# A change to a kernel

A Trainium2 kernel in raw Bass. Each change is traced through the code before it is run; then its result is given, and at the end why.

## The inputs

From the reference program:

~~~python
D_MODEL = 1024
BATCH = 1
SEQ = 256
DEPTH = 2
N_A_LAYERS = DEPTH // 2
N_B_LAYERS = DEPTH - N_A_LAYERS
RMS_EPS = 1e-6
RET_HEADS = D_MODEL // 256
RET_QK_DIM = D_MODEL // RET_HEADS
RET_V_DIM = 2 * D_MODEL // RET_HEADS
RET_IN_WIDTH = 6 * D_MODEL
RET_CHUNK = 128
RET_ROT_BASE = 10000.0
GN_EPS = 1e-6
ATT_HEADS = 16
ATT_HEAD_DIM = D_MODEL // ATT_HEADS
DIL_GROUPS = ((128, 1), (512, 4), (2048, 16))
N_GROUPS = 3
ATT_BLOCK = 128
ROPE_THETA = 500000.0
ROPE_DIMS = ATT_HEAD_DIM // 4
Q_WIDTH = N_GROUPS * ATT_HEADS * ATT_HEAD_DIM
D_FF = 2816
CONV_WIDTH = 3
CTX_LEN = 256
GRID_W = 64
FN_GROUPS = 4
FN_GROUP_DIM = 128
FN_WIDTH = FN_GROUPS * FN_GROUP_DIM
DA_HEADS = 4
DA_HEAD_DIM = 64
DA_V_DIM = 2 * DA_HEAD_DIM
DA_QK_WIDTH = DA_HEADS * 2 * DA_HEAD_DIM
DA_V_WIDTH = DA_HEADS * DA_V_DIM
DA_Q_BLOCK = 128
NA_HEADS = 8
NA_HEAD_DIM = 64
NA_WIDTH = NA_HEADS * NA_HEAD_DIM
NA_ROWS = 8
NA_COLS = 16
NA_Q_BLOCK_W = 16
NA_K_BLOCK_W = 32
ROPE_THETA_2 = 10000.0
def setup_inputs(seed=0):
    out = dict(first_inputs(seed))
    for name, value in second_inputs(seed + 1).items():
        if name != "x":
            out[name + "_2"] = value
    return out
def setup_inputs(seed=0):
    import zlib
    import numpy as np
    out = dict(_drawn_inputs(seed))
    spreads = {}
    factors = {'ret_gn_gain': 2.711,
     'kv_norm': 3.669,
     'norm_ffn_post': 3.246,
     'ffn_conv_b': 3.187,
     'b_ada_2': 3.881,
     'g_mix_2': 8.0,
     'g_ffn_2': 8.0,
     'b_gate_2': 8.0,
     'lam_2': 8.0,
     'subln_g_2': 23.468,
     'rpb_2': 8.0,
     'conv_b_2': 8.0,
     'g_final_2': 8.172}
    for name, (base, spread) in spreads.items():
        noise = np.random.default_rng([zlib.crc32(name.encode()), seed]).standard_normal(out[name].shape)
        drawn = base * np.exp(spread * noise) if base else spread * noise
        out[name] = __import__('jax').numpy.asarray(drawn.astype(out[name].dtype))
    for name, factor in factors.items():
        out[name] = (out[name] * factor).astype(out[name].dtype)
    return out
~~~

## The kernel

This version passes the check below. Parts that the changes do not touch are left out, as marked.

~~~python
import math
from contextlib import ExitStack
import numpy as np
import concourse.bass as bass
from concourse import mybir
F32 = mybir.dt.float32
F32R = mybir.dt.float32r
ALU = mybir.AluOpType
ACT = mybir.ActivationFunctionType
AX = mybir.AxisListType
P = 128
TOK = 256
NT = TOK // P
D = 1024
KD = D // P
BANK = 512
# ... lines 17 to 21 left out
DEPTH = 2
RET_HEADS, RET_DK, RET_DV = 4, 256, 512
GROUPS, ATT_HEADS, HD = 3, 16, 64
# ... lines 25 to 27 left out
NA_HEADS = 8
GRID_W, NA_ROWS, NA_COLS = 64, 8, 16
ROWS = TOK // GRID_W
RPB_H, RPB_R = (2 * NA_ROWS - 1) * (2 * NA_COLS - 1), 2 * NA_COLS - 1
# ... lines 32 to 40 left out
    base, at = {}, 0
# ... lines 42 to 46 left out
    at, where = 0, {}
# ... lines 48 to 62 left out
DFT_FEATURES = NT * TOK
TAB2_W = DFT_FEATURES + 3 * P + 2 * NT * HD + GRID_W
# ... lines 65 to 118 left out
    def __init__(self, name, sem, step=1):
        self.name, self.sem, self.step, self.count = name, sem, step, {}
        self.counted = False
    def begin(self, do):
        self.do, self.n, self.reached = do, 0, {}
        self.units = self.rounded = self.fills = 0
        self.tail = None
    def mark(self, *events):
        self.n += self.step
        if not self.counted:
            for event in events:
                self.count[event] = self.n
        return self.sem, self.step
# ... lines 132 to 134 left out
    def at(self, event):
        return self.sem, (self.count[event] if self.counted else self.count.get(event, 0))
    def last(self):
        return self.sem, self.n
    def wait_ge(self, sem, value):
        if self.reached.get(id(sem), 0) < value:
            self.reached[id(sem)] = value
            self.do.wait_ge(sem, value)
# ... lines 143 to 160 left out
class Joined:
    def __init__(self, first, n, rest):
        self.first, self.n, self.rest = first, n, rest
    def tile(self, k, t):
        return self.first.tile(k, t) if k < self.n else self.rest.tile(k - self.n, t)
class Kernel:
# ... lines 167 to 169 left out
    def __init__(self, nc, ctx, dram):
        self.nc, self.dram = nc, dram
# ... lines 172 to 175 left out
        def two_views(name, width, here=(F32R, "r"), over=(F32, "f")):
            at = -(-nc.sbuf_base // 32) * 32
            first = sb(f"{name}_{here[1]}", width, here[0])
# ... lines 179 to 185 left out
        sb("aT", 2 * KD * TOK)
        self.row = sb("gain_row", D)[:, :]
        self.tab_r, self.tab = two_views("tables", max(TAB1_W, TAB2_W))
# ... lines 189 to 193 left out
        self.aT, self.aT_x = [Split(self.aT_two[:, 0, :, s, :], self.aT_two[:, 1, :, s, :]) for s in range(2)]
# ... lines 195 to 204 left out
        self.mod = sb("mod_cols", DEPTH * 48 * 2)[:, :].rearrange("p (l m s) -> p l m s", l=DEPTH, s=2)
        self.stat = sb("stats", 128)
        self.psum = ctx.enter_context(nc.psum_tensor("acc", [P, N_BANKS, BANK], F32))
        self.pe, self.act, self.dve, self.pool = [Front(n, sem(f"{n}_done")) for n in ("pe", "act", "dve", "pool")]
        self.sp = Front("sp", sem("sp_done"))
# ... lines 210 to 216 stand in the diff
        self.free_banks, self.tenant, self.kept = list(range(N_BANKS)), {}, ()
    def at_r(self, offset, width):
        return self.arena_r[:, offset:offset + width]
    def at(self, offset, width):
        return self.arena[:, offset:offset + width]
# ... lines 222 to 227 left out
    def small(self, key, n=1):
        if key not in self.smalls:
# ... lines 230 to 247 left out
    def ps(self, key):
        b, n = self.place[key]
        if n == 1:
            return self.psum[:, b, :]
        return self.psum[:, b:b + 2, :].rearrange("p b n -> p (b n)")
def pe_bank(K, pe, key, n=1, bank=None):
# ... lines 254 to 262 left out
    K.place[key] = (bank, n)
    for b in range(bank, bank + n):
        before = ("free", K.tenant.get(b))
        if before in K.act.count:
            pe.wait_ge(*K.act.at(before))
        if before in K.dve.count:
            pe.wait_ge(*K.dve.at(before))
        K.tenant[b] = key
# ... lines 271 to 274 left out
def keep_banks(K, *banks):
    K.free_banks += list(K.kept)
    for b in banks:
        K.free_banks.remove(b)
    K.kept = banks
def sp_weights(K, sp):
    for i, unit in enumerate(K.order):
        if i >= K.SLOTS:
            sp.wait_ge(*K.pe.at(("unit", i - K.SLOTS)))
        sp.do.dma_start(K.ring_raw[:, K.slot(i)], K.dram["weights"][unit]).then_inc(K.unit_in[i % K.SLOTS], 16)
# ... lines 285 to 301 left out
def act_unit(K, act, n=1, ahead=None):
# ... lines 303 to 306 left out
def dve_unit(K, dve, n=1, ahead=None):
# ... lines 308 to 323 left out
    pe.do.matmul(out, a.hi, b.hi, start=start, stop=False)
    pe.do.matmul(out, a.hi, b.lo, start=False, stop=False)
# ... lines 326 to 328 left out
def pe_project(K, pe, s, x, n_k, chunks, ready, behind=None, early=False, between=None, banks=(None, None)):
    for c, units in enumerate(chunks):
        keys = [(s, c, t) for t in range(NT)]
        out = [pe_bank(K, pe, key, 1, bank) for key, bank in zip(keys, banks)]
        for u, unit in enumerate(units):
            i, w = pe_unit(K, pe, unit)
            k_here = min(4, n_k - 4 * u)
            for k in range(k_here):
                kk = 4 * u + k
                pe.wait_ge(*ready(kk))
                for t in range(NT):
                    events = []
                    if kk == n_k - 1:
                        events.append(("full", keys[t]))
                    if k == k_here - 1 and t == NT - 1:
                        events.append(("unit", i))
                    pe_products(pe, out[t], x.tile(kk, t), w[:, k * BANK:(k + 1) * BANK], kk == 0, kk == n_k - 1, events)
                if between and k % 2:
                    between(2 * u + k // 2)
            if early and u == 0 and behind:
                behind(c)
        if behind and not early:
            behind(c)
        for key in keys:
            give_bank(K, key)
def pe_wide(K, pe, s, x, n_k, base, ready, behind=None, first=None, between=None):
# ... lines 355 to 357 left out
    for span in spans:
# ... lines 359 to 362 left out
        for at, (n, k, t) in enumerate(steps):
            i, w = held[n]
            kk = 2 * span[n] + k
            if between and len(span) > 1 and 2 * at == len(steps):
                between()
            pe.wait_ge(*ready(kk))
# ... lines 369 to 382 left out
def pe_turn(K, pe, s, n_k, tile, ready, by_class=False):
    for n, k0 in enumerate(range(0, n_k, 2)):
        key = (s, "T", n)
        ps = pe_bank(K, pe, key)
# ... lines 387 to 401 left out
def act_turn(K, act, s, n_k, out, free=(), scale=None, shift=None, first=0):
# ... lines 403 to 405 left out
        key, hi = (s, "T", n), pair(out.hi, k0)
        act.wait_ge(*K.pe.at(("full", key)))
        ps = K.ps(key)
# ... lines 409 to 427 left out
def dve_turn(K, dve, s, n_k, out, free=(), scale=None, shift=None, first=0):
    for x in free:
        dve.wait_ge(*x)
    for n, k0 in list(enumerate(range(0, n_k, 2)))[first:]:
        key, hi, lo = (s, "T", n), pair(out.hi, k0), pair(out.lo, k0)
        ps = K.ps(key) if key in K.place else None
        if shift is not None:
            full = K.at(norm_at(s) + 2048 + (n % 2) * 2 * TOK, 2 * TOK)
            if n % 2:
# ... lines 437 to 440 left out
                dve.do.tensor_scalar(full[:, HALVES[0]], ps[:, HALVES[0]], scale(k0), shift(k0), ALU.mult,
                                     ALU.add).then_inc(*dve.mark())
                dve.do.tensor_scalar(full[:, HALVES[1]], ps[:, HALVES[1]], scale(k0 + 1), shift(k0 + 1), ALU.mult,
                                     ALU.add).then_inc(*dve.mark((s, "full", n), ("free", key)))
# ... lines 445 to 456 left out
EPSILONS = (D * EPS, EPS, P * SUBLN_EPS)
def dve_root(K, dve, key, n=1):
# ... lines 459 to 462 left out
def act_root(K, act, key, total, eps, ready):
# ... lines 464 to 466 left out
    act.do.activation(K.small((key, "root"), n), total, ACT.Sqrt,
                      bias=K.eps[:, EPSILONS.index(eps):EPSILONS.index(eps) + 1]).then_inc(*act.mark((key, "root")))
# ... lines 469 to 474 left out
def normed(K, s=None):
    return K.at(norm_at(s), NT * D).rearrange("p (t d) -> p t d", t=NT)
def dve_norm(K, dve, s, src, ready, free):
# ... lines 478 to 481 left out
    dve.do.tensor_tensor_reduce(out=xn[:, 0, :], in0=src[:, 0, :], in1=src[:, 0, :], scale=1.0, scalar=0.0, op0=ALU.mult,
                                op1=ALU.add, accum_out=K.small((s, "total", 0))).then_inc(*dve.mark((s, "square", 0)))
# ... lines 484 to 498 left out
def pe_norm_turn(K, pe, s, n_s=None):
    xn = normed(K, s)
    pe_turn(K, pe, n_s or s, KD, lambda t, k: xn[:, t, k * P:(k + 1) * P], lambda t: [K.dve.at((s, "xn", t))], s == "n_dil")
def lo_ready(K, s):
    return lambda k: K.dve.at((s, "lo", k // 2))
def everyone(K, event):
    return [K.pe.at(event), K.act.at(event), K.dve.at(event), K.pool.at(event)]
def pool_row(K, pool, s, src):
    pool.wait_for_all(K, (s, "start"))
    pool.do.dma_start(K.row, src.unsqueeze(0).to_broadcast([P, D])).then_inc(*K.dma["row"].mark((s, "row")))
ADA_GROUPS = 3
def act_cond(K, act):
    act.wait_ge(*K.dma["cols"].at("cols"))
    act.do.activation(K.cond, K.col("cond", 0, 16), ACT.Silu).then_inc(*act.mark("cond"))
def pe_fill(K, pe, count=1):
# ... lines 514 to 516 left out
        key = ("ada", group)
        ps = K.ps(key) if k else pe_bank(K, pe, key)
# ... lines 519 to 528 left out
def act_fill(K, act, count=1, ahead=None):
    act_unit(K, act, count, ahead)
    act.fills += count
def dve_fill(K, dve, count=1, ahead=None):
    for _ in range(count):
# ... lines 534 to 536 left out
        if k == KD - 1:
# ... lines 538 to 540 left out
            if ("kept", group - 1) in K.dma["kept"].count:
                dve.wait_ge(*K.dma["kept"].at(("kept", group - 1)))
# ... lines 543 to 550 left out
    key = ("ada_T", group)
    ps = pe_bank(K, pe, key)
# ... lines 553 to 558 left out
def dve_tail(K, dve):
# ... lines 560 to 563 left out
    key = ("ada_T", group)
    d = K.mod[:, l, 16 * g:16 * g + 16, :]
    dve.wait_ge(*K.pe.at(("full", key)))
    bias = K.col("b_ada", 48 * l + 16 * g, 16).rearrange("p (c j) -> p j c", j=4).unsqueeze(3).to_broadcast([P, 4, 4, 2])
    dve.do.tensor_tensor(d.rearrange("p (c j) s -> p j c s", j=4), K.ps(key)[:, 0:32].rearrange("p (j c s) -> p j c s", c=4, s=2),
                         bias, ALU.add).then_inc(*dve.mark(("free", key), ("mod", l, 2 * g), ("mod", l, 2 * g + 1)))
    if g != 1:
# ... lines 571 to 574 left out
        dve.do.scalar_tensor_tensor(d, d, 1.0, gain, ALU.add, ALU.mult).then_inc(*dve.mark(("mod", l, part)))
# ... lines 576 to 585 left out
def act_add_normed(K, act, s, t, scratch, free):
# ... lines 587 to 590 left out
        key = (s, "w", t, c)
# ... lines 592 to 595 left out
    act.do.activation(K.small((s, "total", t)), sums[:, 0:1], ACT.Identity, bias=sums[:, 1:2]).then_inc(*act.mark((s, "total", t)))
    act_root(K, act, (s, "post", t), K.small((s, "total", t)), D * EPS, act.last())
def dve_add_normed(K, dve, s, t, scratch):
# ... lines 599 to 601 left out
    dve.wait_ge(*K.dma["row"].at((s, "row")))
    for c in range(2):
        key, y = (s, "w", t, c), scratch[:, D + c * BANK:D + (c + 1) * BANK]
# ... lines 605 to 608 left out
        dve.do.scalar_tensor_tensor(xo, y, math.sqrt(D), xo, ALU.mult, ALU.add).then_inc(*dve.mark((s, "x", t)))
def act_own_norm(K, act, s, n, src, t, free):
# ... lines 611 to 618 left out
    act.do.activation(K.small(((n, t), "root")), total, ACT.Sqrt, scale=1 / D,
                      bias=K.small((n, "rest", t))).then_inc(*act.mark(((n, t), "root")))
def dve_own_norm(K, dve, s, n, src, t, free, gain=None):
# ... lines 622 to 626 left out
    dve.do.tensor_tensor_reduce(out=xn[:, t, right], in0=src[:, t, right], in1=src[:, t, right], scale=1 / D, scalar=EPS,
                                op0=ALU.mult, op1=ALU.add, accum_out=K.small((n, "rest", t))).then_inc(*dve.mark(((n, t), "rest")))
# ... lines 629 to 648 left out
    for key in keys:
# ... lines 650 to 654 left out
def pe_close_own(K, pe, s, n, x, n_k, base, ready, behind=None):
    pe_wide(K, pe, s, x, n_k, base, ready, behind)
    for t in range(NT):
        for key in wide_keys(s, t):
# ... lines 659 to 665 left out
        for key in wide_keys(s, t):
# ... lines 667 to 670 left out
def act_wide_units(K, act, s, n_k, behind=None, first=None, ahead=None):
# ... lines 672 to 679 left out
def dve_wide_units(K, dve, s, n_k, behind=None, first=None, ahead=None):
# ... lines 681 to 689 left out
def act_follow_own(K, act, s, n, src, scale, shift=None, columns=()):
# ... lines 691 to 693 left out
def dve_follow_own(K, dve, s, n, src, scale, shift=None, columns=()):
# ... lines 695 to 706 left out
def pe_ffn_up(K, pe, s, base, ready, behind):
    for j in range(FF_PAIRS):
        keys = [(s, "up", j, side) for side in range(2)]
        out = [pe_bank(K, pe, key) for key in keys]
        for u in range(2):
            i, w = pe_unit(K, pe, base + 2 * j + u)
            for k in range(4):
                kk = 4 * u + k
# ... lines 715 to 723 left out
        for key in keys:
            give_bank(K, key)
        behind(j)
def act_ffn_up(K, act, s, n_conv, tap, bias, weight, function, behind):
    act.wait_for_all(K, (s, "start"))
    for j in range(FF_PAIRS):
# ... lines 730 to 735 left out
        for f in range(2 * n_conv):
            key = (s, "up", j, f // 2)
            act.wait_ge(*K.pe.at(("full", key)))
            act.do.activation(cb[:, f * TOK:(f + 1) * TOK], K.ps(key)[:, (f % 2) * TOK:(f % 2 + 1) * TOK], ACT.Identity,
                              bias=bias(ff_tile(f, j)), scale=weight(tap, ff_tile(f, j))).then_inc(*act.mark((s, "tap", j, f // 2)))
# ... lines 741 to 780 left out
        key = (s, "up", j, 1)
# ... lines 782 to 809 left out
def pe_close_other(K, pe, s, n, x, n_k, base, ready, first=None):
# ... lines 811 to 813 left out
    def between():
# ... lines 815 to 818 left out
        for key in wide_keys(s, t):
# ... lines 820 to 822 left out
def act_ffn1(K, act, l, n, follow):
    s = f"ffn1_{l}"
    act.here((s, "start"))
    bias, weight = conv1(K, l)
# ... lines 827 to 872 left out
def act_close_other(K, act, s, n, n_k, follow, add, first=None):
# ... lines 874 to 884 left out
def dve_close_other(K, dve, s, n, n_k, follow, add, first=None):
# ... lines 886 to 918 left out
    ps = pe_bank(K, pe, key)
# ... lines 920 to 924 left out
def act_flip_chunk(K, act, key, dst, event, scale=1.0):
# ... lines 926 to 940 left out
        key = (s, "scores", h)
        ps = pe_bank(K, pe, key)
# ... lines 943 to 1048 left out
        key = (s, "scores", h)
# ... lines 1050 to 1055 left out
        key = (s, "values", h, t)
# ... lines 1057 to 1100 left out
GEMM_BANKS, O_BANKS = (4, 5), (6, 7)
# ... lines 1102 to 1116 left out
    at = DIL_WIDTH * (2 * (n % 2) + x)
    return (K.hc_flat, K.tab, K.row)[n // 2][:, at:at + DIL_WIDTH]
def dil_mask(K, t):
    at = DIL_MASK + DIL_WIDTH * t
# ... lines 1121 to 1152 left out
        ps = [pe_bank(K, pe, key) for key in keys]
        pe.wait_ge(*K.act.at((s, "k", 5, 1)))
        for g, (at, width) in enumerate(zip(DIL_AT, DIL_WIDTHS)):
# ... lines 1156 to 1162 left out
        for key in keys:
# ... lines 1164 to 1175 left out
        key = (s, "o", p // 2)
        ps = pe_bank(K, pe, key) if i % 4 == 0 else K.ps(key)
# ... lines 1178 to 1273 left out
def dve_dilated(K, dve, a, n, follow):
    s = "dil"
    dve.here((s, "start"))
    def rotate(name, c):
        for t in range(NT):
# ... lines 1279 to 1293 left out
            dve.do.tensor_tensor(o[:, :, hf:2 * hf], ta[:, :, hf:2 * hf], tb[:, :, 0:hf],
                                 ALU.add).then_inc(*dve.mark((s, name, "rot", c, t)))
# ... lines 1296 to 1347 left out
def pool_dilated(K, pool):
# ... lines 1349 to 1352 left out
    pool.do.dma_start(K.row, K.dram["norm_mix_post"][1].unsqueeze(0).to_broadcast([P, D])).then_inc(*K.dma["row"].mark((s, "row")))
# ... lines 1354 to 1358 left out
BIAS = 17408
ACC = 14336
GATE_BIAS = 2048
RPB_SPAN = (ROWS - 1) * RPB_R + GRID_W
# ... lines 1363 to 1374 left out
class Attention:
# ... lines 1376 to 1378 left out
        self.diff = kind == "diff"
        self.first, self.heads = (1, DA_HEADS) if self.diff else (4, NA_HEADS)
# ... lines 1381 to 1399 left out
    def near_e(self, K, i, x=None):
# ... lines 1401 to 1403 left out
    def bias(self, K, p, x):
        return K.at(NEAR_BIAS + 1024 * (p % 2) + 512 * x, 512)
    def raw_bias(self, K, h):
        at = TAB2_W + h * RPB_SPAN
# ... lines 1408 to 1416 left out
def in_unit(l, c):
    base, _ = unit_base()
    return [base[f"in_{l}"] + 2 * c, base[f"in_{l}"] + 2 * c + 1]
def pe_fourier(K, pe, s):
    u = tokens(K, BIAS)
    pe.wait_ge(*K.dma["tab2"].at("tab2"))
    pe.wait_ge(*K.act.at((s, "u", 1)))
    for g in range(4):
        key = (s, "dft", g)
        ps = pe_bank(K, pe, key)
# ... lines 1427 to 1440 left out
        key = (s, "dft2", g)
        ps = pe_bank(K, pe, key)
# ... lines 1443 to 1451 left out
def pe_diff_step(K, pe, A, i):
    s, n_kt, last = A.s, A.width // P, len(A.items)
    def scores(n):
        t, h = A.items[n]
        keys = [(s, "scores", n, m) for m in range(2)]
        ps = [pe_bank(K, pe, key) for key in keys]
        pe.wait_ge(*K.act.at((s, "q", 1)))
        for j, (kk, _) in enumerate(A.keys):
            for m in range(2):
                rows = slice(HD * m, HD * (m + 1))
                ins = pe.do.matmul(ps[m][:, j * TOK:(j + 1) * TOK], A.q[rows, h, t * P:(t + 1) * P], kk[rows, h, :],
                                   start=j == 0, stop=j == len(A.keys) - 1)
                if j == len(A.keys) - 1:
                    ins.then_inc(*pe.mark(("full", keys[m])))
        for key in keys:
            give_bank(K, key)
    def turn(n):
        key = (s, "turn", n)
        ps = pe_bank(K, pe, key)
        pe.wait_ge(*K.dve.at((s, "weights", n)))
        for j in range(n_kt):
            ins = pe.do.transpose(ps[:, j * P:(j + 1) * P], A.e(K, n, 0)[:, j * P:(j + 1) * P], K.ident)
        ins.then_inc(*pe.mark(("full", key)))
        give_bank(K, key)
    def values(n):
        t, h = A.items[n]
        key = (s, "o", t)
        ps = pe_bank(K, pe, key, 1, O_BANKS[t]) if h == 0 else K.ps(key)
        pe.wait_ge(*K.act.at((s, "pT", n)))
        pe.wait_ge(*K.act.at((s, "v", 1)))
        for j in range(n_kt):
            vv = A.keys[j // NT][1][:, j % NT, h * P:(h + 1) * P]
            ins = pe.do.matmul(ps[:, h * P:(h + 1) * P], A.pT(K, n)[:, j * P:(j + 1) * P], vv, start=j == 0, stop=j == n_kt - 1)
        ins.then_inc(*pe.mark(("full", key), (s, "values", n)))
    if i < last:
        scores(i)
    if 0 <= i - 2 < last:
        turn(i - 2)
    if 0 <= i - 3 < last:
        values(i - 3)
# ... lines 1492 to 1502 left out
        n, key = i - 2, (s, "turn", i - 2)
# ... lines 1504 to 1507 left out
def dve_diff_step(K, dve, A, i):
    s, last = A.s, len(A.items)
    def combine(n):
# ... lines 1511 to 1516 left out
        dve.do.scalar_tensor_tensor(e0, e0, r[:, 0:1], e1, ALU.mult, ALU.add).then_inc(*dve.mark((s, "weights", n)))
# ... lines 1518 to 1523 left out
    def output(n):
# ... lines 1525 to 1527 left out
        key, o, sq = (s, "o", t), A.out(K, t), K.at(DA_SQUARES + 512 * t, BANK)
# ... lines 1529 to 1533 left out
        dve.do.tensor_reduce(K.sums[:, t * DA_HEADS:(t + 1) * DA_HEADS], sq.rearrange("p (h d) -> p h d", d=P), AX.X,
                             ALU.add).then_inc(*dve.mark((s, "sums", t)))
# ... lines 1536 to 1556 left out
        key = (s, "turn", n)
        ps = pe_bank(K, pe, key, 2 * w // BANK)
# ... lines 1559 to 1567 left out
        key = (s, "o", p // 2)
        ps = pe_bank(K, pe, key, 1, O_BANKS[p // 2]) if (t, p % 2) == (0, 0) else K.ps(key)
# ... lines 1570 to 1581 left out
        key = (s, "scores", n)
        ps = pe_bank(K, pe, key, 2)
        pe.wait_ge(*K.act.at((s, "q", 1)))
        for j, (kk, _) in enumerate(A.keys):
# ... lines 1586 to 1602 left out
        key = (s, "turn", i - 2)
# ... lines 1604 to 1611 left out
        key, low = (s, "scores", i), K.small((s, "low", i), 2)
# ... lines 1613 to 1621 left out
def dve_near_step(K, dve, A, i):
# ... lines 1623 to 1638 left out
    if i < last:
        p, t = A.items[i]
        key, low = (s, "scores", i), K.small((s, "low", i), 2)
        dve.wait_ge(*K.pe.at(("full", key)))
        for x in range(2):
            ps = K.ps(key)[:, BANK * x:BANK * x + w]
            if A.biased:
                if i >= 4:
                    dve.wait_ge(*K.pe.at((s, "values", i - 4)))
                dve.wait_ge(*K.pool.at((s, "bias", i)))
# ... lines 1649 to 1653 left out
def pool_near(K, pool, A):
# ... lines 1655 to 1658 left out
    pool.wait_ge(*K.dma["tab2"].at("tab2"))
    for n, (p, t) in enumerate(A.items):
        if n % 4 == 0:
            pool.wait_ge(*K.dma["rpb"].at((s, "raw", t)))
# ... lines 1663 to 1668 left out
        for x in range(2):
            if n < 2:
                pool.do.memset(A.bias(K, p, x)[:, TOK:2 * TOK], 0.0).then_inc(*pool.mark())
            dst = A.bias(K, p, x)
# ... lines 1673 to 1675 left out
            pool.do.tensor_tensor(turned, mask, rows, ALU.subtract).then_inc(*pool.mark((s, "bias", n)))
# ... lines 1677 to 1679 left out
def pool_raw_bias(K, pool, A, t):
    dst = K.tab[:, TAB2_W:TAB2_W + NA_HEADS * RPB_SPAN].rearrange("p (h s) -> p h s", s=RPB_SPAN)
    for rr in range(P // GRID_W):
        qr = t * (P // GRID_W) + rr
        src = bass.AP(tensor=K.dram["rpb"].tensor,
                      offset=A.l * NA_HEADS * RPB_H + RPB_H - 1 - (NA_ROWS - 1 - qr) * RPB_R - (NA_COLS - 1) - (RPB_SPAN - 1),
                      ap=[[1, GRID_W], [RPB_H, NA_HEADS], [1, RPB_SPAN]])
# ... lines 1687 to 1694 stand in the diff
                          (K.dve if A.rope else K.act).at((A.s, name, "in", t)))
    return flips
def act_heads(K, act, A, name, only_kv, before):
    if A.rope:
        return
    for t in range(NT):
        key = heads_key(A, name, t)
# ... lines 1702 to 1704 left out
        act.do.activation(A.head_in(K, t, only_kv)[0], K.ps(key), ACT.Copy).then_inc(
            *act.mark(("free", key), (A.s, name, "in", t)))
def dve_heads(K, dve, A, name, before):
    if not A.rope:
        return
    for t in range(NT):
        key = heads_key(A, name, t)
        out, ta, tb = A.head_in(K, t, False)
        cs = [K.tab[:, o + t * HD:o + (t + 1) * HD].unsqueeze(1).to_broadcast([P, 8, HD]) for o in (COS2, SIN2)]
# ... lines 1714 to 1716 left out
        dve.wait_ge(*K.dma["tab2"].at("tab2"))
# ... lines 1718 to 1724 left out
        dve.do.tensor_tensor(half(out, 1), half(ta, 1), half(tb, 0), ALU.add).then_inc(*dve.mark((A.s, name, "in", t)))
def act_heads_turned(K, act, A, name, dst, scale=1.0):
# ... lines 1727 to 1738 left out
def pool_keep_rows(K, pool, l, part):
    group = ADA_GROUPS * l + part // 2
    pool.wait_ge(*K.dve.at(("rows", group)))
    for n in range(2):
        at = 32 * (2 * (part % 2) + n)
        pool.do.dma_start(K.dram["gate_rows"][l, part // 3, :, n * BANK:(n + 1) * BANK],
                          K.cond_rows[at:at + 2, :]).then_inc(*K.dma["kept"].mark(("kept", group)))
def pool_gate_row(K, pool, l, part, ctx):
    s = gate_of(l, part, ctx)
    bias = K.at(GATE_BIAS, D)
    pool.here((s, "begin"))
    pool.wait_for_all(K, (s, "begin"))
    pool.do.dma_start(bias, K.dram["b_ada"][l, part * D:(part + 1) * D].unsqueeze(0).to_broadcast([P, D])).then_inc(
        *K.dma["row"].mark())
    pool.wait_ge(*K.dma["kept"].at(("kept", ADA_GROUPS * l + part // 2)))
    pool.do.dma_start(K.row, gate_rows(K, l, part, ctx).unsqueeze(0).to_broadcast([P, D])).then_inc(
        *K.dma["row"].mark((s, "loaded")))
    pool.wait_ge(*K.dma["row"].at((s, "loaded")))
    pool.do.tensor_tensor(K.row, K.row, bias, ALU.add).then_inc(*pool.mark((s, "row")))
def dve_add_gated(K, dve, s, row, res, t, free, scratch=None):
    for x in free:
        dve.wait_ge(*x)
    dve.wait_ge(*K.pool.at((row, "row")))
    for c in range(2):
        key, y = (s, "w", t, c), K.at((BIAS if scratch is None else scratch) + c * BANK, BANK)
        xo = res[:, t, c * BANK:(c + 1) * BANK]
        dve.wait_ge(*K.pe.at(("full", key)))
        dve.do.tensor_tensor(y, K.ps(key), K.row[:, c * BANK:(c + 1) * BANK], ALU.mult).then_inc(*dve.mark(("free", key)))
        dve.wait_ge(*dve.last())
        dve.do.tensor_tensor(xo, xo, y, ALU.add).then_inc(*dve.mark((s, "x", t), (s, "x", t, c)))
# ... lines 1769 to 1775 stand in the diff
    pe.here((s, "start"))
    ready = lo_ready(K, a)
    todo = [lambda: pe_tail(K, pe)]
    if only_kv:
        pe_modulation(K, pe, 1, 0)
        pe_modulation(K, pe, 1, 1)
    else:
        pe_project(K, pe, (s, "u"), K.aT, KD, [in_unit(l, 0)], ready, lambda c: pe_tail(K, pe))
    diff, near = kinds(K, s, ctx, l)
    if only_kv:
        for A in (diff, near):
            k_flips = pe_heads(K, pe, A, "k", a, A.first + 1, only_kv, lambda c: pe_tail(K, pe))
            pe_project(K, pe, (A.s, "v"), K.aT, KD, [in_unit(l, A.first + 2)], ready, lambda c, k_flips=k_flips: k_flips(), early=True)
    if only_kv:
# ... lines 1790 to 1792 left out
    def behind_k(c):
        pe_tail(K, pe)
        pe_fourier(K, pe, s)
    k_flips = pe_heads(K, pe, diff, "k", a, diff.first + 1, only_kv, behind_k)
    def behind_q(c):
        pe_fourier_features(K, pe, s)
# ... lines 1799 to 1815 stand in the diff
        pe_near_step(K, pe, near, i)
    def near_end(c):
        for i in range(NEAR_STEPS - 2, NEAR_STEPS):
            pe_near_step(K, pe, near, i)
        pe.here((s, "merge"))
    keep_banks(K, *GEMM_BANKS, *O_BANKS)
    pe_project(K, pe, (s, "g", 0, 0), K.aT, KD, [in_unit(l, 7)], ready, near_end, True, None, GEMM_BANKS)
    keep_banks(K)
    def turn_out():
        pe_turn(K, pe, (diff.s, "out"), 4, lambda t, k: diff.out(K, t)[:, k * P:(k + 1) * P], lambda t: [K.dve.at((diff.s, "out", t))])
    row = gate_of(l, 2, ctx)
# ... lines 1827 to 1830 left out
    step = 0
    for j in range(2):
        for br in range(3):
# ... lines 1834 to 1867 left out
def act_mix(K, act, l, ctx, n, follow):
    s, only_kv = mix_tag(l, ctx), ctx and l == DEPTH - 1
# ... lines 1870 to 1878 left out
    diff, near = kinds(K, s, ctx, l)
    if only_kv:
        for A in (diff, near):
# ... lines 1882 to 1931 left out
    row = gate_of(l, 2, ctx)
# ... lines 1933 to 1935 left out
    step = 0
    for j in range(2):
        for br in range(3):
# ... lines 1939 to 1966 left out
def dve_mix(K, dve, l, ctx, n, follow):
    s, only_kv = mix_tag(l, ctx), ctx and l == DEPTH - 1
# ... lines 1969 to 1978 left out
    diff, near = kinds(K, s, ctx, l)
    if only_kv:
        for A in (diff, near):
# ... lines 1982 to 2004 left out
    for i in range(NEAR_STEPS):
        if i >= NEAR_STEPS - 2:
            dve_unit(K, dve, 1)
        dve_near_step(K, dve, near, i)
    dve.here((s, "merge"))
    dve_diff_scale(K, dve, diff)
    def turn_out():
        dve_turn(K, dve, (diff.s, "out"), 4, branch(K, 1), [dve.at(("lambda", l))], lambda k: K.keep_cols[:, 8 * l + 6:8 * l + 7])
    row = gate_of(l, 2, ctx)
# ... lines 2014 to 2017 left out
    step = 0
    for j in range(2):
        for br in range(3):
            i = step % 2
            if step:
                dve_unit(K, dve, 2)
            dve_tail(K, dve)
            if step == 0:
# ... lines 2026 to 2032 stand in the diff
                if step == 0:
# ... lines 2034 to 2040 stand in the diff
                turn_out()
                dve.here((row, "begin"))
            for t in range(NT):
                key, g = ((s, "b", j, br), 0, t), K.at(1024 * i + 512 * t, 512)
                dst = acc[:, t, j * BANK:(j + 1) * BANK]
                dve.wait_ge(*K.pe.at(("full", key)))
                dve.wait_ge(*K.act.at((s, "gate", step, t)))
                if br == 0:
# ... lines 2049 to 2053 left out
                dve.do.tensor_tensor(dst, dst, g, ALU.add).then_inc(*dve.mark((s, "acc", t, j), (s, "acc_step", step)))
# ... lines 2055 to 2059 left out
    add = lambda t: dve_add_gated(K, dve, s, row, res, t, everyone(K, (s, "merged")) if t == 0 else [dve.at((s, "x", 0))])
    if (l, ctx) == (DEPTH - 1, 0):
        dve_wide_units(K, dve, s, KD, None, lambda: turn_acc(1), 2)
        for t in range(NT):
            add(t)
            dve_own_norm(K, dve, s, n, K.x, t, everyone(K, (s, "low")))
# ... lines 2066 to 2071 stand in the diff
    if not only_kv:
# ... lines 2073 to 2078 stand in the diff
        step = 0
        for j in range(2):
# ... lines 2081 to 2089 stand in the diff
    for event in ("end", "merged", "begin", "low"):
        pool.here((s, event))
def ffn2_tag(l, ctx):
    return f"ffn2_{l}_{'ctx' if ctx else 'lat'}"
def conv2(K, l):
    return (lambda tile: K.col("conv2_b", 44 * l + tile)), (lambda k, tile: K.col("conv2_w", (3 * l + k) * 44 + tile))
def up2_fill(l, j):
    return l == 0 and 1 <= j <= 8
def pe_ffn2(K, pe, l, ctx, a, n):
    base, _ = unit_base()
    s, row = ffn2_tag(l, ctx), gate_of(l, 5, ctx)
    pe.here((s, "start"))
    def behind(j):
        pe_tail(K, pe)
        if j == 0:
            pe_modulation(K, pe, l, 5)
            pe.here((row, "begin"))
        if up2_fill(l, j):
            pe_fill(K, pe)
    pe_ffn_up(K, pe, s, base[f"up2_{l}"], lo_ready(K, a), behind)
# ... lines 2110 to 2113 left out
def act_ffn2(K, act, l, ctx, n, follow):
    s, row = ffn2_tag(l, ctx), gate_of(l, 5, ctx)
    act.here((s, "start"))
    bias, weight = conv2(K, l)
# ... lines 2118 to 2128 left out
def dve_ffn2(K, dve, l, ctx, n, follow):
    s, row = ffn2_tag(l, ctx), gate_of(l, 5, ctx)
# ... lines 2131 to 2143 left out
    def add(t):
# ... lines 2145 to 2148 left out
JOINT = "ffn2_0"
JOINT_TAGS = ("ffn2_0_ctx", "ffn2_0_lat")
JOINT_H, JOINT_TMP, JOINT_Y = 4096, 15360, 3072
JOINT_PARTS = [(0, 2), (1, 3)]
def joint_aT(K):
    return [K.aT, K.aT_x]
# ... lines 2155 to 2162 left out
        self.K, self.stream = K, stream
    def place(self, u):
        at = JOINT_TMP + 1024 * ((FF_PAIRS * self.stream + u + 1) % 3)
        return Split(self.K.at_r(at, BANK), self.K.at_r(at + BANK, BANK))
    def tile(self, k, t):
        return self.place(k // 2)[:, k % 2 * TOK + t * P:k % 2 * TOK + (t + 1) * P]
def joint_ready(K, stream):
    return lambda k: K.dve.at((JOINT, "lo", stream, k // 2))
def pe_joint_first(K, pe, held, stream, ready, between):
    keys = [(JOINT, "first", stream, side) for side in range(2)]
# ... lines 2173 to 2179 stand in the diff
            events = []
            if kk == KD - 1 and f % 2:
                events.append(("full", keys[f // 2]))
            if stream and k == 3 and f == 3:
                events.append(("unit", i))
            pe_products(pe, out[f // 2][:, (f % 2) * TOK:(f % 2 + 1) * TOK], w[:, k * BANK + f * P:k * BANK + (f + 1) * P],
                        joint_aT(K)[stream][:, kk, :], kk == 0 and f % 2 == 0, kk == KD - 1 and f % 2 == 1, events)
    for key in keys:
        give_bank(K, key)
def pe_joint(K, pe, a, b, n):
# ... lines 2190 to 2197 left out
    pe_joint_first(K, pe, held, 0, lo_ready(K, a), lambda: pe_norm_turn(K, pe, b))
    behind(0)
    pe_joint_first(K, pe, held, 1, lo_ready(K, b), lambda: None)
    for j in range(1, FF_PAIRS):
        keys = {f: (s, "up", j, f) for part in JOINT_PARTS for f in part}
        out = {}
        for u in range(2):
            i, w = pe_unit(K, pe, base["up2_0"] + 2 * j + u)
            for k in range(4):
                kk = 4 * u + k
# ... lines 2208 to 2217 left out
        for key in keys.values():
# ... lines 2219 to 2228 left out
def act_joint_first(K, act, stream):
    bias, weight = conv2(K, 0)
    cb = joint_tmp(K, stream)
    for f in range(4):
        key = (JOINT, "first", stream, f // 2)
        act.wait_ge(*K.pe.at(("full", key)))
        act.do.activation(cb[:, f * TOK:(f + 1) * TOK], K.ps(key)[:, (f % 2) * TOK:(f % 2 + 1) * TOK], ACT.Identity,
                          bias=bias(ff_tile(f, 0)), scale=weight(1, ff_tile(f, 0))).then_inc(*act.mark((JOINT, "tap", stream, f // 2)))
# ... lines 2237 to 2239 left out
def act_joint_taps(K, act, j, x):
    bias, weight = conv2(K, 0)
# ... lines 2242 to 2246 left out
        key = (JOINT, "up", j, f)
# ... lines 2248 to 2303 left out
def dve_joint_taps(K, dve, ps, buf, tile, key, m, side):
    _, weight = conv2(K, 0)
    for i, (k, sh) in enumerate(CENTRED_TAPS[1:]):
# ... lines 2307 to 2310 left out
        dve.do.scalar_tensor_tensor(d, x[:, :, max(0, sh):TOK - max(0, -sh)], weight(k, tile), d, ALU.mult,
                                    ALU.add).then_inc(*dve.mark(("free", key), (JOINT, "conv", m, side)))
# ... lines 2313 to 2315 left out
        key, cols = (JOINT, "first", stream, f // 2), slice((f % 2) * TOK, (f % 2 + 1) * TOK)
# ... lines 2317 to 2325 left out
        key = (JOINT, "up", j, f)
# ... lines 2327 to 2354 left out
def dve_joint(K, dve, b, inside, n, follow):
# ... lines 2356 to 2390 left out
    add = lambda t: dve_add_gated(K, dve, tag, gate_of(0, 5, 0), K.x, t, [dve.last()], JOINT_Y)
# ... lines 2392 to 2408 left out
def dve_output(K, dve, s, t):
    dve.wait_ge(*K.dma["row"].at("g_final"))
# ... lines 2411 to 2419 left out
LAMBDAS = 3072
# ... lines 2421 to 2427 left out
def dve_lambdas(K, dve):
    lam = K.at(LAMBDAS, 512)
    dve.wait_ge(*K.dma["lam"].at("lam"))
    for l in range(DEPTH):
        k = K.keep_cols[:, 8 * l:8 * l + 8]
        for i in range(2):
# ... lines 2434 to 2436 left out
            dve.do.tensor_reduce(k[:, i:i + 1], a, AX.X, ALU.add).then_inc(*dve.mark(("lambda_sums", l)))
# ... lines 2438 to 2440 left out
        dve.do.tensor_scalar(k[:, 5:6], k[:, 4:5], -lambda_init(l), None, ALU.add).then_inc(*dve.mark())
# ... lines 2442 to 2445 left out
    at = lambda s: (lambda K: x_ready(K, s))
# ... lines 2447 to 2452 left out
def sp_program(K, sp, out):
    sp.do.dma_start(K.x[:, 0, :], K.dram["x"][0, 0:P, :]).then_inc(*K.dma["x0"].mark("x0"))
    sp_weights(K, sp)
    for t in range(NT):
        for c in range(2):
            cols = slice(c * BANK, (c + 1) * BANK)
            sp.wait_ge(*K.dve.at(("y", "xn", t, c)))
            sp.do.dma_start(out[0, t * P:(t + 1) * P, cols], normed(K)[:, t, cols]).then_inc(*K.dma["out"].mark(("out", t)))
    sp.wait_ge(*K.dma["out"].at(("out", NT - 1)))
# ... lines 2462 to 2476 left out
def act_program(K, act):
    f = follows(K)
    act.warms = 0
    act.do.dma_start(K.x[:, 1, :], K.dram["x"][0, P:2 * P, :]).then_inc(*K.dma["x1"].mark("x1"))
    act.do.dma_start(K.cols[:, :], K.dram["cols"]).then_inc(*K.dma["cols"].mark("cols"))
# ... lines 2482 to 2485 left out
    act.wait_ge(*K.dma["cols"].at("cols"))
# ... lines 2487 to 2500 left out
def dve_program(K, dve):
# ... lines 2502 to 2504 left out
    dve.wait_ge(*K.dma["cols"].at("cols"))
# ... lines 2506 to 2518 left out
def pool_program(K, pool):
    pool.do.memset(K.ident_plain, 0.0).then_inc(*pool.mark())
    pool.wait_ge(*pool.last())
    pool.do.affine_select(out=K.ident_plain, in_=K.ident_plain, compare_op=ALU.not_equal, fill=1.0, base=0, pattern=[[-1, P]],
                          channel_multiplier=1).then_inc(*pool.mark("ident"))
# ... lines 2524 to 2527 left out
    pool.do.dma_start(K.tab[:, 0:TAB1_W], K.dram["tab1"]).then_inc(*K.dma["tab"].mark("tab"))
# ... lines 2529 to 2533 left out
    pool.do.dma_start(K.tab[:, 0:TAB2_W], K.dram["tab2"]).then_inc(*K.dma["tab2"].mark("tab2"))
    pool.do.dma_start(K.hc, K.dram["ctx"].rearrange("b (t p) d -> p (b t) d", p=P)).then_inc(*K.dma["hc"].mark("hc"))
# ... lines 2536 to 2538 left out
    pool.do.dma_start(K.at(LAMBDAS, 512), K.dram["lam"].rearrange("l a d -> (l a d)").unsqueeze(0).to_broadcast([P, 512])).then_inc(
# ... lines 2540 to 2546 left out
    pool.do.dma_start(K.hc_flat[:, 0:D], K.dram["g_final"].unsqueeze(0).to_broadcast([P, D])).then_inc(*K.dma["row"].mark("g_final"))
# ... lines 2548 to 2604 left out
def kernel(**inputs):
# ... lines 2606 to 2637 left out
    dram = {k[3:]: nc.dram_tensor(k, v.shape, F32, kind="ExternalInput").ap() for k, v in arrays.items()}
    dram["gate_rows"] = nc.dram_tensor("gate_rows", (DEPTH, 2, 2, D), F32, kind="Internal").ap()
# ... lines 2640 to 2643 left out
~~~

## The check

Each version is built for the chip and then run in the instruction-level simulator with its race detector on. The run must end, and the outputs must be finite and agree with the reference within bounds. A version can fail by a data race, a semaphore race, a deadlock, NaN or inf, wrong values, a read of memory that it has not written, or a refusal by the build. The simulator fills memory that was never written with NaN and refuses most reads of bytes that still belong to an earlier tile. The race detector takes semaphore waits and drains, with what follows from them, as order. Queue order serves between TensorE's matmuls and transposes, except in the row-tile case below; on another engine it does not order a compute instruction's write after an earlier compute instruction's read, whatever the distance. It also counts as data races, when nothing orders them, two engines on one PSUM bank and 32-partition quadrant, reads included; two matmuls from different row tiles of one tiling mode into one bank and quadrant; and two Pool instructions in which different Q7 cores both read or both write the same 16 partitions, the cores being counted from each operand's start partition. A wait on an engine's compute instruction covers its earlier compute instructions. Most reads of SBUF or PSUM bytes last written under another tensor's name are refused, padding included.

## Change 1, to the kernel above

~~~diff
--- before.py
+++ after.py
@@ -210,7 +210,7 @@
         self.w_hi, self.w_lo = sem("weight_hi_rounded"), sem("weight_lo_rounded")
         self.unit_in = [sem(f"unit_in_{i}") for i in range(self.SLOTS)]
         self.dma = {n: Front(n, sem(f"in_{n}"), 16) for n in ("x0", "x1", "hc", "cols", "tab", "tab2", "row", "rpb", "bias0",
-                                                             "bias1", "lam", "kept", "out")}
+                                                             "bias1", "first", "lam", "kept", "out")}
         self.place, self.smalls, self.small_at = {}, {}, self.WARMS
         self.order, self.roundings = [], [0]
     def begin(self):
@@ -1687,8 +1687,8 @@
         pool.do.dma_start(dst[rr * GRID_W:(rr + 1) * GRID_W, :, :], src).then_inc(*K.dma["rpb"].mark((A.s, "raw", t)))
 def heads_key(A, name, t):
     return ((A.s, name), 0, t)
-def pe_heads(K, pe, A, name, a, c, only_kv, behind, between=None, early=False):
-    pe_project(K, pe, (A.s, name), K.aT, KD, [in_unit(A.l, c)], lo_ready(K, a), behind, early, between)
+def pe_heads(K, pe, A, name, a, c, only_kv, behind, between=None, early=False, banks=(None, None)):
+    pe_project(K, pe, (A.s, name), K.aT, KD, [in_unit(A.l, c)], lo_ready(K, a), behind, early, between, banks)
     def flips():
         for t in range(NT):
             pe_flip_chunk(K, pe, (A.s, name, "T", t), A.head_in(K, t, only_kv)[0],
@@ -1769,7 +1769,7 @@
 def kinds(K, tag, ctx, l):
     return [Attention(K, tag, kind, ctx, l) for kind in ("diff", "near")]
 def merge_fills(l, step):
-    return l * (1, 1, 1, 1, 2, 2)[step]
+    return l * (1, 2, 2, 2, 1, 0)[step]
 def pe_mix(K, pe, l, ctx, a, n):
     base, _ = unit_base()
     s, only_kv = mix_tag(l, ctx), ctx and l == DEPTH - 1
@@ -1799,17 +1799,17 @@
         k_flips()
     q_flips = pe_heads(K, pe, diff, "q", a, diff.first, only_kv, behind_q)
     pe_project(K, pe, (diff.s, "v"), K.aT, KD, [in_unit(l, diff.first + 2)], ready, lambda c: q_flips(), early=True)
-    keep_banks(K, *O_BANKS)
+    keep_banks(K, *GEMM_BANKS, *O_BANKS)
     near_k = pe_heads(K, pe, near, "k", a, near.first + 1, only_kv, lambda c: pe_tail(K, pe),
-                      lambda n: pe_diff_step(K, pe, diff, n))
-    near_q = pe_heads(K, pe, near, "q", a, near.first, only_kv, lambda c: near_k(), lambda n: pe_diff_step(K, pe, diff, 4 + n), True)
+                      lambda n: pe_diff_step(K, pe, diff, n), False, GEMM_BANKS)
+    near_q = pe_heads(K, pe, near, "q", a, near.first, only_kv, lambda c: near_k(), lambda n: pe_diff_step(K, pe, diff, 4 + n), True,
+                      GEMM_BANKS)
     def between_v(n):
         if n < 3:
             pe_diff_step(K, pe, diff, 8 + n)
         if n == 2:
             pe_near_step(K, pe, near, 0)
             pe_near_step(K, pe, near, 1)
-    keep_banks(K, *GEMM_BANKS, *O_BANKS)
     pe_project(K, pe, (near.s, "v"), K.aT, KD, [in_unit(l, near.first + 2)], ready, lambda c: near_q(), True, between_v, GEMM_BANKS)
     keep_banks(K, *O_BANKS)
     for i in range(2, NEAR_STEPS - 2):
@@ -2026,7 +2026,7 @@
                 dve_modulation(K, dve, l, 2)
             if step == 4:
                 turn_acc(0)
-            dve.wait_ge(*K.dma[f"bias{i}"].at((s, "b_gate", step)))
+            dve.wait_ge(*gate_lane(K, step).at((s, "b_gate", step)))
             for t in range(NT):
                 key, g = ((s, "g", j, br), 0, t), K.at(1024 * i + 512 * t, 512)
                 dve.wait_ge(*K.pe.at(("full", key)))
@@ -2034,7 +2034,7 @@
                     dve.wait_for_all(K, (s, "merge"))
                 if step >= 2:
                     dve.wait_ge(*dve.at((s, "acc_step", step - 2)))
-                dve.do.tensor_tensor(g, K.ps(key), K.at(BIAS + 512 * i, 512), ALU.add).then_inc(
+                dve.do.tensor_tensor(g, K.ps(key), gate_bias(K, step), ALU.add).then_inc(
                     *dve.mark(("free", key), (s, "g", step, t)))
             dve_unit(K, dve, 1)
             if step == 0:
@@ -2066,6 +2066,15 @@
         dve_turn(K, dve, n, KD, K.aT, turn_free(K, s) + follow.columns(K), follow.scale(K), follow.shift(K))
     else:
         dve_close_other(K, dve, s, n, KD, follow, add, lambda: turn_acc(1))
+def gate_bias(K, step):
+    at = TAB2_W + NA_HEADS * RPB_SPAN
+    return K.at(BIAS + BANK * (step % 2), BANK) if step else K.tab[:, at:at + BANK]
+def pool_gate_bias(K, pool, l, s, step):
+    n = BANK * (2 * (step % 3) + step // 3)
+    pool.do.dma_start(gate_bias(K, step), K.dram["b_gate"][l][n:n + BANK].unsqueeze(0).to_broadcast([P, BANK])).then_inc(
+        *gate_lane(K, step).mark((s, "b_gate", step)))
+def gate_lane(K, step):
+    return K.dma[f"bias{step % 2}" if step else "first"]
 def pool_mix(K, pool, l, ctx):
     s, only_kv = mix_tag(l, ctx), ctx and l == DEPTH - 1
     pool.here((s, "start"))
@@ -2073,6 +2082,7 @@
         _, near = kinds(K, s, ctx, l)
         if near.biased:
             pool_raw_bias(K, pool, near, 0)
+        pool_gate_bias(K, pool, l, s, 0)
         pool_near(K, pool, near)
         pool.here((s, "merge"))
         pool.wait_for_all(K, (s, "merge"))
@@ -2081,9 +2091,8 @@
             for br in range(3):
                 if step >= 2:
                     pool.wait_ge(*K.act.at((s, "gate", step - 2, NT - 1)))
-                row = K.dram["b_gate"][l][(2 * br + j) * BANK:(2 * br + j + 1) * BANK]
-                pool.do.dma_start(K.at(BIAS + 512 * (step % 2), 512), row.unsqueeze(0).to_broadcast([P, BANK])).then_inc(
-                    *K.dma[f"bias{step % 2}"].mark((s, "b_gate", step)))
+                if step:
+                    pool_gate_bias(K, pool, l, s, step)
                 if step == 1:
                     pool_gate_row(K, pool, l, 2, ctx)
                 step += 1
@@ -2173,7 +2182,7 @@
     out = [pe_bank(K, pe, key) for key in keys]
     for kk in range(KD):
         (i, w), k = held[kk // 4], kk % 4
-        if kk == 6:
+        if kk == 7:
             between()
         pe.wait_ge(*ready(kk))
         for f in range(4):
~~~

### Trace

1. Hunks in order.
 - A DMA front `first` is added: one more semaphore, step 16.
 - `pe_heads` gains `banks`, passed to `pe_project`.
 - `merge_fills` becomes `l * (1, 2, 2, 2, 1, 0)[step]`; it touches ring units, the `("ada", group)` bank and the tails.
 - `pe_mix`: banks 4, 5, 6, 7 are kept from near `k` on; near `k` and near `q` accumulate in `GEMM_BANKS`.
 - `dve_mix`: step 0 waits on `gate_lane` and reads `gate_bias`.
 - New `gate_bias`, `pool_gate_bias` and `gate_lane`: step 0 uses `K.tab` behind the raw bias and semaphore `first`.
 - `pool_mix`: the step 0 DMA is issued before `pool_near`; the rest stay in the loop.
 - `pe_joint_first`: `between()` moves from kk 6 to kk 7.

2. Does the new row index pick the same bias? Old offset: `(2 * br + j) * BANK` with step = 3j + br. New: `n = BANK * (2 * (step % 3) + step // 3)`. Step 0 gives 0 both ways; step 3 (j=1, br=0) gives 512 both ways; step 5 (j=1, br=2) gives 5*512 both ways. The same slice is taken, so values are kept.

3. Where does the step 0 row lie? `TAB2_W` = 512 + 384 + 256 + 64 = 1216. `RPB_SPAN` = 3*31 + 64 = 157, eight heads make 1256. The raw bias covers columns 1216..2471; the gate row covers 2472..2983. There is no overlap with the tab2 load (0..1215) or with raw bias, whose last head ends at 2472.
 The tensor has `max(TAB1_W, TAB2_W)` columns. `TAB1_W` must be at least 2984; its definition is left out. The passing code already writes to column 2471, so `TAB1_W` governs, but the last 512 columns cannot be confirmed. This stays an open risk.

4. Who writes and reads those bytes? The DMA writes through `K.tab` and DVE reads through `K.tab`, the same F32 name. The operand is a `[P, 512]` SBUF slice beside one PSUM input, so the Vector instruction has one PSUM tensor only, as the Trainium skill's PSUM page demands. DVE waits `gate_lane(K, step).at((s, "b_gate", step))`, the full 16 of that DMA. The read follows the write.

5. Can the early DMA overwrite bytes still read? In a second mix, the earlier reader is DVE's step 0 add. Pool in the earlier mix waited `K.act.at((s, "gate", step - 2, NT - 1))` at step 2, which is gate 0 of the last token tile. The act lines are left out, but a gate has to take DVE's `("g", 0, t)` output. So the old read is over before the next mix begins on Pool.
 In the first mix the earlier contents are tab1 data. The tab2 load replaces the same tensor's tables ahead on the Pool queue, and the waits ahead of it are left out; a wait on the engines' finish with tab1 would cover the tail too. Raw bias likewise writes past 1216 in its printed loop without a wait of its own. No printed line leaves a reader.

6. Is `first` raced? Each mix adds 16, and DVE waits 16 times the mix number. The next increment's DMA is issued after Pool has seen gate 0, which is behind DVE's wait on `first`. No two DMAs on `first` are in flight together. For `only_kv` no DMA and no wait exist: Pool's DMA is inside `if not only_kv`, and DVE returns under `if only_kv` before its wait.

7. Do lanes `bias0` and `bias1` still work? `bias0` now carries steps 2 and 4 only. Step 2 is issued after gate 0, step 4 after gate 2, which is behind DVE's wait for step 2. `bias1` carries 1, 3, 5 as before. Step 1's DMA writes BIAS+512 after `pool.wait_for_all(K, (s, "merge"))`; step 2's writes BIAS+0 after the same wait. The old contents at BIAS are covered by that wait. Pool issues `pool_gate_row` at step 1 as before.

8. Fills. Old sum 1+1+1+1+2+2 = 8; new sum 1+2+2+2+1+0 = 8. Does the number of units match over engines? All sides read `merge_fills`. A zero count was already met at l = 0 for every step, where `range(0)` does nothing. If the eight fills are one group, it closes at step 4 in place of step 5, so the tail may run in step 5. DVE does `dve_unit(K, dve, 2)` and then `dve_tail(K, dve)` there, so the weights for the step's gate project are rounded before DVE waits for `ada_T`. The PE tail placement in that loop is left out. Its bank comes from a pool from which the `ada` bank has been returned. No cycle shows in printed lines.

9. Bank lists at the earlier keep. `keep_banks(K, *GEMM_BANKS, *O_BANKS)` removes 4..7 from the free list. Is one of them held? Each `pe_project` ends with `give_bank` for its keys, and the `v` project before it has ended. No `ada` bank is printed as live. The later call, now dropped, removed the same four. `keep_banks(K, *O_BANKS)` after `v` returns all four and removes 6 and 7. The lists balance.

10. Are four rotating banks enough? A diff step takes two score banks, one turn bank, and an O bank given explicitly. The score and turn banks are given back at issue, so the list 0..3 never empties: scores hold two, are given, then turn holds one. Flips and `pe_tail` take theirs in between. In `between_v` the same four banks already served steps 8..10 and the near steps with `n=2` scores. The waits on old tenants protect data.

11. Does fixing banks 4 and 5 close a cycle? Near `q` now begins by waiting for `("free", (near.s, "k"), 0, t)`, where any free bank could do before. PE has issued diff steps 0..3 by then, and steps 4.. come inside near `q`. The evacuation of near `k` must therefore stand on act or DVE ahead of diff step 4. Its `before` is None, so that evacuation waits for no flips. Near `v` similarly waits for near `q`, whose `before` could be the `near_k()` flips, issued in near `q` after unit 0. Those are earlier.
 The order of `act_heads` or `dve_heads` against diff steps 4 and 5 is in left-out lines. The old flips of near `k` came after steps 4 and 5. The printed lines do not show a later evacuation.

12. PSUM sharing. A GEMM bank is written by PE only after the tenant's free event; `start` is at kk == 0 of each tile in its own bank. Scores in 0..3 and O in 6, 7 share none of it. No collision arises.

13. `kk == 7`. Ready is `K.dve.at((s, "lo", k // 2))`, so kk 6 and 7 both wait for `lo` 3. Before, the turn of `b` stood ahead of that wait; now it is behind kk 6. Would DVE make `lo` 3 of `a` only after b's turn? It belongs to the turn of `a`, whose banks PE filled earlier, and nothing printed makes it depend on `b`. The two `first` banks are held and the turn uses others. The accumulation group in the held banks is not touched by transposes in other banks. This closes.

14. Weighing. No certain fault was met. The riskiest new access is the `first` DMA into `K.tab` columns 2472..2983, closed for reuse by the Pool wait on gate 0 and for reading by DVE's `gate_lane` wait. The residual risks are the unseen `TAB1_W` and the unseen evacuation order for near `k` (a deadlock if it stands after diff step 4). The forecast is that the version runs and agrees.

Verdict before the run: it passes the check (chance of passing: 73 in 100).

### Result

The version passed the check. It also gave the right result on a Trainium2 chip.

## Why change 1 passed

A near version failed with a semaphore race:

~~~text
SemaphoreRace: DVE (I-15510) waits for semaphore $120 in_bias0 >= 48, which can be met by Pool (I-19770) (incremented it to 48) and also by Pool (I-19775) (incremented it to 64): on hardware the wait may pass after either.
~~~

From that version to this one:

~~~diff
--- before.py
+++ after.py
@@ -211,5 +211,5 @@
         self.unit_in = [sem(f"unit_in_{i}") for i in range(self.SLOTS)]
         self.dma = {n: Front(n, sem(f"in_{n}"), 16) for n in ("x0", "x1", "hc", "cols", "tab", "tab2", "row", "rpb", "bias0",
-                                                             "bias1", "lam", "kept", "out")}
+                                                             "bias1", "first", "lam", "kept", "out")}
         self.place, self.smalls, self.small_at = {}, {}, self.WARMS
         self.order, self.roundings = [], [0]
@@ -2027,5 +2027,5 @@
             if step == 4:
                 turn_acc(0)
-            dve.wait_ge(*K.dma[f"bias{i}"].at((s, "b_gate", step)))
+            dve.wait_ge(*gate_lane(K, step).at((s, "b_gate", step)))
             for t in range(NT):
                 key, g = ((s, "g", j, br), 0, t), K.at(1024 * i + 512 * t, 512)
@@ -2073,5 +2073,7 @@
     n = BANK * (2 * (step % 3) + step // 3)
     pool.do.dma_start(gate_bias(K, step), K.dram["b_gate"][l][n:n + BANK].unsqueeze(0).to_broadcast([P, BANK])).then_inc(
-        *K.dma[f"bias{step % 2}"].mark((s, "b_gate", step)))
+        *gate_lane(K, step).mark((s, "b_gate", step)))
+def gate_lane(K, step):
+    return K.dma[f"bias{step % 2}" if step else "first"]
 def pool_mix(K, pool, l, ctx):
     s, only_kv = mix_tag(l, ctx), ctx and l == DEPTH - 1
~~~

The riskiest spot is the step 0 bias DMA, moved ahead of `pool_near` and of the merge `wait_for_all`. The rule is in the message: a wait must not be one that either of two increments can meet, where the one it does not count is ordered neither after the wait nor after the increments it counts. The Trainium skill's DMA page warns likewise about two DMAs in flight sharing one semaphore.

In the near version step 0 used `bias0` together with steps 2 and 4, so the first full mix raised it to 16, 32 and 48 and the next mix's step 0 to 64. The third count on that lane is the first mix's step 4, so DVE's wait for 48 is its wait for that row. After that DMA, Pool waits for gate 3 at step 5, which shows neither that DVE has passed its step 4 wait nor that the step 4 row has landed. Pool could then issue the next mix's early row, and I-19775 could meet the wait meant for I-19770. Before the change, the merge wait stood between the two.

Here `return K.dma[f"bias{step % 2}" if step else "first"]` gives the early row its own semaphore, and DVE waits on the same lane. `first` rises by 16 per full mix. Before its next increment Pool has waited for gate 0, `("gate", step - 2, NT - 1)` at step 2, which follows DVE's step 0 wait and read. Steps 2 and 4 stay on `bias0`, behind the merge wait of each mix.

The trace in hindsight. The forecast was right. Step 6 decided it: a mix raises `first` once, and Pool sees gate 0 before the next mix's DMA. Step 5 gives the same order for the bytes, and step 7 covers the shared lanes within a mix, though it never says that the merge wait also stands between one mix's last count on `bias0` and the next mix's step 2.

Recounted: 1216, 2472, 2984, and 8 fills either way.

Steps 3, 5, 8 and 11 rested on left-out lines: the width of `tables`, the act gate lines, the merge loop's tails and the evacuation of near `k`. The pass settles for this build that the row fits and that the fixed banks close no cycle; the chip run also gave the right result.

To carry over. When a DMA is hoisted ahead of a phase barrier, check its semaphore as well as its bytes: it is enough that, before the hoisted DMA can be issued, either the consumer has passed its wait for the previous count on that lane or the increments which that wait counts are known to have landed, the last count of the previous pass included.
